# A change to a kernel

A Trainium2 kernel in Tile. Each change is traced through the code before it is run; then its result is given, and at the end why.

## The inputs

From the reference program:

~~~python
D_MODEL = 1024
BATCH = 1
SEQ = 512
DEPTH = 1
DEC_BATCH = 8
DEC_SEQ = 8
PAST_LEN = 2048
PAGE_SIZE = 128
A_HEADS = 8
A_KV_GROUPS = 2
A_HPG = A_HEADS // A_KV_GROUPS
A_HEAD_DIM = 64
A_WIDTH = A_HEADS * A_HEAD_DIM
A_KV_WIDTH = A_KV_GROUPS * A_HEAD_DIM
CMP_BLOCK = 32
CMP_STRIDE = 16
SLC_BLOCK = 64
N_SELECT = 16
WINDOW = 512
Q_BLOCK = 128
ROPE_THETA = 10000.0
FORCE_SCORE = 1e4
NEG_INF = -1e30
B_HEADS = 4
B_KEY_DIM = 128
B_VAL_DIM = 128
B_KWIDTH = B_HEADS * B_KEY_DIM
B_WIDTH = B_HEADS * B_VAL_DIM
HGRN_CHUNK = 64
D_FF = 2816
FFN_CONV = 3
EPS = 1e-6
IN_WIDTHS = (A_WIDTH, 2 * A_KV_WIDTH, 2 * A_KV_WIDTH, 2 * A_KV_WIDTH, 3 * A_HEADS,
             B_KWIDTH, B_KWIDTH, B_WIDTH, B_WIDTH, 2 * D_MODEL)
D_IN = sum(IN_WIDTHS)
kernel_name = 'nsa_hgrn2_gated_merge_convffn_step'
~~~

The reference program's inputs, by name, type and shape:

~~~text
x_prompt: float32 [1, 512, 1024]
x_sample: float32 [8, 8, 1024]
cache_cmp_kv: float32 [1, 160, 128, 2, 2, 64]
cache_slc_kv: float32 [1, 160, 128, 2, 2, 64]
page_table: int32 [8, 16]
state_win_kv: float32 [1, 8, 512, 2, 2, 64]
state_hgrn: float32 [1, 8, 4, 128, 128]
state_ffn_conv: float32 [1, 8, 2, 2816]
attn_norm_g: float32 [1, 1024]
w_in: float32 [1, 1024, 5400]
q_norm_g: float32 [1, 64]
k_norm_g: float32 [1, 3, 64]
cmp_pos_emb: float32 [1, 2, 32, 64]
cmp_w1: float32 [1, 2, 2048, 64]
cmp_w2: float32 [1, 2, 64, 64]
hgrn_lb_logits: float32 [2, 512]
hgrn_norm_g: float32 [1, 128]
w_branch: float32 [1, 1024, 1024]
w_out: float32 [1, 1024, 1024]
ffn_norm_g: float32 [1, 1024]
ffn_w_in: float32 [1, 1024, 5632]
ffn_conv_w: float32 [1, 3, 2816]
ffn_conv_b: float32 [1, 2816]
ffn_w_out: float32 [1, 2816, 1024]
~~~

## The kernel

This version passes the check below. Parts that the changes do not touch are left out, as marked.

~~~python
from contextlib import contextmanager, nullcontext
from types import SimpleNamespace
import numpy as np
import concourse.bass as bass
import concourse.tile as tile
from concourse import mybir
F32 = mybir.dt.float32
F32R = mybir.dt.float32r
I32 = mybir.dt.int32
U8 = mybir.dt.uint8
AF = mybir.ActivationFunctionType
ALU = mybir.AluOpType
AX = mybir.AxisListType.X
PSUM = bass.MemoryType.PSUM
# ... lines 15 to 20 left out
NF = 22
EPS = 1e-6
BIG = 1e30
HF = 288
NPOOL = 160
QKV_CUTS = (0, 262, 524, 786, 1048, 1304)
def shape_constants():
# ... lines 28 to 30 left out
    c["ident"] = np.eye(128, dtype=f)
# ... lines 32 to 42 left out
    bb, t = p // 64, p % 8
    nm = np.zeros((128, 4, 64), f)
    kb, kt = np.arange(64) // 8, np.arange(64) % 8
    for pr in range(4):
        ok = (kb[None, :] == 2 * pr + bb[:, None]) & (kt[None, :] <= t[:, None])
        nm[:, pr] = np.where(ok, 0, BIG)
    c["newmask"] = nm.reshape(128, -1)
    c["winmask"] = np.where(np.arange(512)[None, :] > t[:, None], 0, BIG).astype(f)
# ... lines 51 to 54 left out
    c["stack"] = (p[:, None] % 64 == np.arange(64)[None, :]).astype(f)
    c["hsum"] = ((bb[:, None] == bb[None, :]) & (g[:, None] == g[None, :]) & (t[:, None] == t[None, :])).astype(f)
# ... lines 57 to 61 left out
    for pr in range(4):
        oh[(2 * pr + bb) * 8 + t, pr, p] = 1
    c["onehot"] = oh.reshape(128, -1)
    hg = (p % 64) // 8
    c["hsel"] = np.repeat((hg[:, None] == np.arange(8)[None, :]).astype(f), 3, axis=1)
    ps = np.zeros((128, 2, 2, 2), f)
    for cx, cw in THREE:
        for r in range(2):
            ps[2 * cx + r, cw, r] = 1
    c["psel"] = ps.reshape(128, -1)
    bm = np.zeros((128, 8), f)
    bm[:64] = (np.arange(64)[:, None] // 8 == np.arange(8)[None, :])
    c["bmask"] = bm
    return c
CONST_GROUPS = {
# ... lines 77 to 83 stand in the diff
    c = shape_constants()
    off, span, parts, at = {}, {}, [], 0
    for group, names in CONST_GROUPS.items():
        start = at
        for n in names:
            off[n] = (group, at - start, c[n].shape[1])
            parts.append(c[n])
            at += c[n].shape[1]
        span[group] = (start, at)
    return np.ascontiguousarray(np.concatenate(parts, axis=1), dtype=np.float32), off, span
def level_masks():
# ... lines 95 to 109 left out
    out.append(m4.reshape(128, -1))
    return np.ascontiguousarray(np.concatenate(out, axis=1))
def rope_tables():
# ... lines 113 to 116 left out
    t = np.stack([np.concatenate([cos, cos], 1), np.concatenate([-sin, sin], 1)], axis=1)
# ... lines 118 to 121 left out
def layouts(x_prompt, x_sample, cache_cmp_kv, cache_slc_kv, page_table, state_win_kv, state_hgrn, state_ffn_conv,
# ... lines 123 to 132 left out
    for i, (lo, hi) in enumerate(zip(QKV_CUTS, QKV_CUTS[1:])):
# ... lines 134 to 145 left out
    gk = np.stack([q_norm_g[0], k_norm_g[0, 0], k_norm_g[0, 1], k_norm_g[0, 2]])
    a["gqk"] = c(np.concatenate([gk, np.roll(gk, 32, axis=1)], 0).reshape(1, 512))
# ... lines 148 to 151 left out
    a["small"] = c(np.concatenate(small, axis=1))
# ... lines 153 to 156 left out
    a["pc"] = c(cache_cmp_kv[0].reshape(NPOOL, 8, 8, 2, 2, 2, 64).transpose(4, 0, 3, 6, 2, 5, 1)
                .reshape(2, NPOOL, 128, 128))
    ks = cache_slc_kv[0]
    a["pkv"] = c(np.stack([ks[:, :, 0].transpose(0, 2, 3, 1).reshape(NPOOL, 128, 128),
                           ks[:, :, 1].reshape(NPOOL, 128, 128)], axis=2).reshape(NPOOL, 128, 256))
    a["pt"] = c(page_table.reshape(1, 128))
    sw = state_win_kv[0]
    a["wk"] = c(sw[:, :, 0].transpose(0, 2, 3, 1).reshape(4, 2, 128, 512).transpose(0, 2, 1, 3))
    a["wv"] = c(sw[:, :, 1].reshape(4, 2, 4, 128, 128).transpose(0, 3, 1, 2, 4).reshape(4, 128, 2, 512))
# ... lines 166 to 170 left out
OUTS = {
    "yT": (128, KT, T),
    "kvc": (576, 256), "kvs": (576, 256), "kvw": (512, 256),
# ... lines 174 to 177 left out
def results(o):
    y = o["yT"].transpose(2, 1, 0).reshape(T, D)
    def kv(n):
        a = o[n].reshape(-1, 2, 2, 64)
        return a[:512].reshape(1, 1, 512, 2, 2, 64), a[512:].reshape(1, 8, 8, 2, 2, 64)
    cp, cs = kv("kvc")
    sp, ss = kv("kvs")
    cv = o["conv"].transpose(2, 1, 0).reshape(18, FF)
    c = np.ascontiguousarray
    return (c(y[:512].reshape(1, 512, D)), c(y[512:].reshape(8, 8, D)), cp, cs, sp, ss,
# ... lines 188 to 190 left out
THREE = ((0, 0), (0, 1), (1, 0))
DEBUG = False
FIRST = 2
QPL = "phi"
GPL = "plo"
SQP = ()
ADP = (3, 5, 7)
NSP = 0
# ... lines 199 to 220 stand in the diff
MPE = 2
MQ = "sync"
PF = 2
PTS = 4
ZB = 3
STEPS = (4,5,6,7)
PLAN = {"A0": 2, "A1": 2, "A2": 2, "A3": 2}
# ... lines 228 to 241 stand in the diff
MHEAD = 1
MBK = 2
CHUNKS = (3, 4, 4)
NW4 = 10
class Rows:
    def __init__(self, tiles):
        self.tiles = tiles
    def __getitem__(self, at):
        p, k, *c = at
        return self.tiles[k // 4][(p, k % 4, *c)]
class Layer:
    def __init__(self, tc, a, o, tap=None):
# ... lines 254 to 262 left out
        self.nsplit = NSP
        self.pool_every = 3
        self.kv = []
        self.page_dma = None
        self.nraw = None
    def load_consts(self, pool, group, **tag):
        lo, hi = self.span[group]
        t = pool.tile([128, hi - lo], F32, name="c_" + group, **tag)
        self.nc.sync.dma_start(t, self.a["consts"][:, lo:hi])
        self.group[group] = t
    def cst(self, name, rows=128):
        group, at, n = self.off[name]
        return self.group[group][0:rows, at:at + n]
# ... lines 276 to 280 left out
    def bank(self, tag):
        pool, n, bufs = self.bank_pools[tag]
        return pool.tile([128, 512] if n == 1 else [128, n, 512], F32, name="ps_" + tag, tag=tag, bufs=bufs)
    def split(self, hi, lo, src, scale=None, eng=None):
        nc = self.nc
        if scale is None:
            self.copied = nc.scalar.copy(hi, src)
            (eng or nc.vector).tensor_tensor(lo, src, hi.bitcast(F32), op=ALU.subtract)
        else:
            nc.scalar.activation(hi, src, AF.Copy, scale=scale)
            nc.vector.scalar_tensor_tensor(lo, src, scale, hi.bitcast(F32), op0=ALU.mult, op1=ALU.subtract)
    def wload(self, dram, kt, cols, queue=None):
        raw = self.ring.tile([128, kt, cols], F32, name="wraw", tag="wraw", bufs=self.nraw)
        self.wdma = (queue or self.nc.sync).dma_start(raw, dram)
        return raw
    def wsplit(self, dram, kt, cols, place=None, raw=None):
        nc = self.nc
        if raw is None:
            raw = self.wload(dram, kt, cols)
        pool, tag, *bufs = place or (self.ring, "wsp")
        sp = pool.tile([128, 2, kt, cols], F32R, name="wsp", tag=tag, **({"bufs": bufs[0]} if bufs else {}))
        self.nsplit += 1
        self.split(sp[:, 0], sp[:, 1], raw, eng=nc.gpsimd if self.nsplit % self.pool_every == 0 else nc.vector)
        return sp
    def whalf(self, src, eng=None):
        sp = self.ring.tile([128, 2, 4, 128], F32R, name="w4", tag="w4", bufs=NW4)[:, :, 0:src.shape[1]]
        self.split(sp[:, 0], sp[:, 1], src, eng=eng)
        return sp
    def whalves(self, dram):
        raw = self.wload(dram, KT, 128)
        out = []
        for i in range(2):
            self.nsplit += 1
            out.append(self.whalf(raw[:, 4 * i:4 * i + 4], self.nc.gpsimd if self.nsplit % self.pool_every == 0 else self.nc.vector))
        return out
    def wcols(self, dram, cols):
        out = []
        for k in range(0, KT, 4):
            sp = self.wsplit(dram[:, k:k + 4], 4, cols)
            out += [sp[:, :, i] for i in range(4)]
        return out
    def gemm(self, ps, parts, n0=0, n=None):
        nc = self.nc
        todo = [(w, wk, x, xk, c) for (w, wks, x, xks) in parts for wk, xk in zip(wks, xks) for c in THREE]
        n = len(todo) if n is None else n
        for i, (w, wk, x, xk, (cw, cx)) in enumerate(todo):
            for h in range(2):
                self.last = nc.tensor.matmul(ps[:, h, 0:HF], w[wk // 4][:, cw, wk % 4] if isinstance(w, list) else w[:, cw, wk, :], (x[cx] if isinstance(x, list) else x[:, cx])[:, xk, h * HF:(h + 1) * HF],
# ... lines 329 to 349 left out
    def pool(self, name, bufs=1, side=None):
        return self.tc.tile_pool(name=name, bufs=bufs, side=side, reuse_waits="tile")
    def main(self):
# ... lines 353 to 359 left out
        self.vcf = self.kcp.tile([128, 4, 2, 128], F32, name="vcf")
        psh = self.banks("psH", lv=(2, 1), ps=(1, 3), pc=(1, 1))
# ... lines 362 to 422 left out
            nc.vector.tensor_scalar(dg[0:r, j * 128:j * 128 + r], self.cst("ident", r)[:, 0:r], rt[0:r, j:j + 1], None, op0=ALU.mult)
# ... lines 424 to 454 left out
        ps = self.bank("ps")
# ... lines 456 to 480 left out
    def tok_out(self, outs, ps, n, j, tmp_pool, tag="up", bufs=None):
# ... lines 482 to 491 left out
    def project(self, w, p, scale, tag="g"):
        ps = self.bank(tag)
# ... lines 494 to 526 left out
        nc.scalar.activation(th, z, AF.Tanh, scale=0.5)
# ... lines 528 to 546 left out
    def totals(self, p, t4, nb, tag):
        nc = self.nc
        g = nc.gpsimd
        pt = p.tile([128, nb, 4], F32, name="pt", tag="pt" + tag)
# ... lines 551 to 567 left out
        at = pb.shape[3] - 6 * m
# ... lines 569 to 572 left out
    def hgrn_chain(self, p, h, f, k, mv):
        nc, o = self.nc, self.o
        V, G = nc.vector, nc.gpsimd
# ... lines 576 to 579 left out
        Q = p.tile([128, T], F32, name="Q", tag="Qx", bufs=2)
# ... lines 581 to 583 left out
        pt, u, t4 = self.totals(p, f4, 144, "1")
# ... lines 585 to 590 left out
        V.tensor_tensor(Q_, Q, fl(pt), op=ALU.mult)
        Q = Q_
# ... lines 593 to 595 left out
        for c2 in range(2):
# ... lines 597 to 602 left out
            A = AT[:, 2 * c2:2 * c2 + 2]
# ... lines 604 to 608 left out
        Qs = Q[:, 512:576].rearrange("p (b j m) -> p b j m", j=2, m=4)
# ... lines 610 to 629 left out
        for l, m in ((1, 4), (2, 16)):
# ... lines 631 to 634 left out
            pt, u, t4 = self.totals(p, tm, nb, str(m))
# ... lines 636 to 650 left out
            Q, K = Q_, K_
# ... lines 652 to 656 left out
        ps = self.bank("ps")
        for c in range(4):
            nc.tensor.matmul(ps[0:64, c * 64:c * 64 + 64], k2[:, c, 0], q2[:, c, 1], start=c == 0, stop=True,
                             skip_group_check=True)
# ... lines 661 to 666 left out
        ps = self.bank("ps")
        for c in range(4):
            nc.tensor.transpose(ps[:, c * 128:c * 128 + 128], K[:, c * 128:c * 128 + 128], self.cst("ident"))
        nc.scalar.copy(kT.rearrange("p c k -> p (c k)"), ps)
        kS = p.tile([64, 128], F32, name="kS", tag="kS")
        ps = self.bank("ps")
        nc.tensor.transpose(ps[0:64, 0:128], Ksam, self.cst("ident"))
        nc.scalar.copy(kS, ps[0:64, 0:128])
        psu = self.bank("ps")
        S = p.tile([128, 4, 128], F32, name="S", tag="S")
        for c in range(4):
            self.last = nc.tensor.matmul(psu[:, c * 128:c * 128 + 128], kT[:, c], self.vb[:, c, x, hv], start=c == 0, stop=True,
                             skip_group_check=True)
# ... lines 680 to 684 left out
        po = self.bank("ps")
# ... lines 686 to 694 left out
        for b in range(8):
            nc.tensor.matmul(po2[:, 8 * b:8 * b + 8], s0[:, b], Qsam[:, 8 * b:8 * b + 8], start=False, stop=b == 7,
                             skip_group_check=True)
# ... lines 698 to 716 left out
        ps = self.bank("ps")
# ... lines 718 to 725 left out
    def hgrn(self, p, q):
# ... lines 727 to 734 left out
        nxt = self.hgrn_inputs(p, 0, q)
        self.cmp = None
        for h in range(4):
# ... lines 738 to 749 left out
            po = self.hgrn_chain(p, h, *nxt)
# ... lines 751 to 754 left out
            if h < 3:
                nxt = self.hgrn_inputs(p, h + 1, q)
# ... lines 757 to 770 left out
        raw = q.tile([1, 128], I32, name="praw_t", tag="cpre")
# ... lines 772 to 782 left out
        raw = q.tile([64, 2, 64], F32, name="w2raw", tag="cup")
# ... lines 784 to 789 left out
    def cmp_pos(self, q):
        nc = self.nc
        X = q.tile([128, 2, 8, 2, 2], F32R, name="Xp")
        self.split(X[:, :, :, 0], X[:, :, :, 1], self.pos)
        ps = self.bank("pc")
# ... lines 795 to 800 left out
        ps = self.bank("pc")
# ... lines 802 to 817 left out
        V = nc.vector
# ... lines 819 to 825 left out
        nc.scalar.activation(th, pre, AF.Tanh, scale=0.5)
# ... lines 827 to 837 left out
    def pages(self, q, dram, b):
        nc = self.nc
        raw = q.tile([128, 16, 128], F32, name="praw", tag="praw", bufs=2)
# ... lines 841 to 845 left out
        self.split(by_page(hi), by_page(lo), raw.rearrange("p n (x c) -> p n x c", c=8),
                   eng=nc.gpsimd if self.nsplit % 4 == 0 else nc.vector)
        return hi, lo
    def cmp_sample(self, q):
        nc = self.nc
        V = nc.vector
        todo = [(pr, j, bb) for pr in range(4) for j in range(2) for bb in range(2)]
        split = lambda pr, j, bb: [t.rearrange("p (q g) n c -> p q (g n c)", g=2) for t in self.pages(q, self.a["pc"][j], 2 * pr + bb)]
        x = split(*todo[0])
        rest = None
        for i, (pr, j, bb) in enumerate(todo):
# ... lines 857 to 874 left out
        V = nc.vector
# ... lines 876 to 886 left out
        nc.scalar.activation(th, pre, AF.Tanh, scale=0.5)
        V.scalar_tensor_tensor(pre, th, 1.0, pre, op0=ALU.add, op1=ALU.mult)
# ... lines 889 to 891 left out
        ps = self.bank("pc")[:, 0:256].rearrange("p (g x) -> p g x", g=2)
# ... lines 893 to 901 left out
    def cmp_prompt(self, p):
        nc = self.nc
        X = p.tile([128, 2, 2, 8, 64], F32R, name="Xc")
# ... lines 905 to 909 left out
                    nc.tensor.transpose(ps[0:64, i * 128:i * 128 + 128], self.kvc[:, i, at:at + 64], self.cst("ident"))
# ... lines 911 to 916 left out
        for j in range(2):
            ps = self.bank("pc")
            for k in range(8):
                nc.tensor.matmul(ps[:, 0:128], self.w1[:, 0, j, k], X[:, :, j, k], start=k == 0, stop=False,
                                 skip_group_check=True)
                nc.tensor.matmul(ps[:, 0:64], self.w1[:, 1, j, k], X[:, 0, j, k], start=False, stop=k == 7,
                                 skip_group_check=True)
# ... lines 924 to 937 left out
    def qkv(self, rings):
# ... lines 939 to 944 left out
        self.kvs = kp.tile([64, 3, 256], F32, name="kvs")
        self.qs_ = kp.tile([64, 512], F32, name="qs_")
        with self.pool("q1") as p:
# ... lines 948 to 963 left out
            def outs(b, j):
                kv, r = rows(j)
# ... lines 966 to 1002 left out
    def rotate(self, p, j, z, nh, cs, dst):
# ... lines 1004 to 1012 left out
        rr = p.tile([128, 8], F32, name="rr", tag="rr", bufs=2)
# ... lines 1014 to 1026 left out
        at = 0
# ... lines 1028 to 1031 left out
    def gate(self, p, i, d, tag, bufs=2):
        nc = self.nc
        ps = self.bank(tag)
# ... lines 1035 to 1038 left out
        nc.scalar.activation(z, z, AF.Tanh, scale=0.5)
# ... lines 1040 to 1045 left out
        self.nsplit = GNS
# ... lines 1047 to 1099 left out
    def head(self, p, g, h, ks, vs):
        nc = self.nc
        V = nc.vector
# ... lines 1103 to 1106 left out
        ps = self.bank("sa")
# ... lines 1108 to 1116 left out
        nm = p.tile([128, 3, 4], F32, name="nm", tag="nm", bufs=2)
        sm = p.tile([128, 3, 4], F32, name="sm", tag="sm", bufs=2)
# ... lines 1119 to 1124 left out
        nc.scalar.activation(sc, sc, AF.Exp, scale=-1.0)
        V.tensor_reduce(sm[:, 0], sc, axis=AX, op=ALU.add)
        sP = []
        for i in range(4):
# ... lines 1129 to 1143 left out
            for b in range(2):
                V.tensor_tensor_reduce(out=s[:, b], in0=pv[b], in1=self.cst("tri")[:, 512 - n:512], scale=1.0,
                                       scalar=3e38, op0=ALU.add, op1=ALU.min, accum_out=nm[:, 1 + b, i:i + 1])
                nc.scalar.activation(s[:, b], s[:, b], AF.Exp, scale=-1.0, bias=nm[:, 1 + b, i:i + 1],
                                     accum_out=sm[:, 1 + b, i:i + 1])
        rr = p.tile([128, 3, 4], F32, name="rr", tag="rr", bufs=2)
        V.reciprocal(rr, sm)
        V.tensor_tensor(rr, rr, self.gt[:, 0:4, hd * 3:hd * 3 + 3].rearrange("p i c -> p c i"), op=ALU.mult)
        V.tensor_tensor(rr[:, 0, 0:1], rr[:, 0, 0:1], self.cst("rowok"), op=ALU.mult)
        for i in range(4):
            nc.gpsimd.tensor_scalar(sP[i][:, 0], sP[i][:, 0], rr[:, 1, i:i + 1], 1.0, op0=ALU.mult, op1=ALU.mult)
            nc.gpsimd.tensor_scalar(sP[i][:, 1], sP[i][:, 1], rr[:, 2, i:i + 1], 1.0, op0=ALU.mult, op1=ALU.mult)
        nc.gpsimd.tensor_tensor(sc, sc, rr[:, 0].unsqueeze(2).to_broadcast([128, 4, 32]), op=ALU.mult)
        ptc = p.tile([32, 2, 512], F32R, name="ptc", tag="ptc")
        ps = self.bank("sb")
        for i in range(4):
            nc.tensor.transpose(ps[0:32, i * 128:i * 128 + 128], sc[:, i], self.cst("ident"))
        self.split(ptc[:, 0], ptc[:, 1], ps[0:32])
        po = self.bank("hp")
# ... lines 1163 to 1165 left out
        first = True
        self.tails = []
        for l in parts:
            ps = self.bank("sb")
            for n, (b, j, i) in enumerate(l):
                nc.tensor.transpose(ps[:, n * 128:n * 128 + 128], sP[i][:, b, j * 128:j * 128 + 128], self.cst("ident"))
            pt = p.tile([128, 2, 512], F32R, name="pts", tag="pts", bufs=PTS)
            self.split(pt[:, 0], pt[:, 1], ps)
            n = 0
            while n < 4:
                b, j, i = l[n]
                m = 4 - i
                for c in range(2):
                    last = nc.tensor.matmul(po[:, i * 128:512], vs[:, j, b].rearrange("p a d -> p (a d)"),
                                     pt[:, c, n * 128:(n + m) * 128], start=first, stop=False, skip_group_check=True)
                    first = False
                n += m
            self.tails.append(last)
        for c in range(2):
            nc.tensor.matmul(po, self.vcs[:, g].rearrange("p a d -> p (a d)"), ptc[:, c], start=False, stop=c == 1,
                             skip_group_check=True)
        up = p.tile([64, 512], F32, name="pup", tag="pup")
        nc.scalar.copy(up, po[64:128])
        dst = self.oa[(h % 2) * 64:(h % 2) * 64 + 64, 2 * g + h // 2, 0:512]
        V.tensor_tensor(dst, po[0:64], up, op=ALU.add)
    def merge_half(self, d):
        nc = self.nc
        at, tag = ((self.kcp, "kcf"), (self.xp, "rsb"))[d % 2]
# ... lines 1194 to 1199 left out
        with self.tc.issue_after(self.last.ins):
            ps = self.fill_bank()
            for n, (k, (cw, cx)) in enumerate((k, t) for k in range(4) for t in THREE):
                self.last = nc.tensor.matmul(ps, w[:, cw, k], self.oas0[:, cx, k], start=n == 0, stop=n == 11)
# ... lines 1204 to 1207 left out
    def first_half(self, r):
        if r[0] == 0:
            self.oas0 = self.xp.tile([128, 2, 4, HF], F32R, name="oas0", tag="hi0")
        for i in r:
            self.split(self.oas0[:, 0, i], self.oas0[:, 1, i], self.oa[:, i, 0:HF])
# ... lines 1213 to 1215 left out
    def prefetch(self, n):
        while len(self.ready) < n and self.merging < sum(PLAN.values()):
            g = self.merge_half(self.merging)
            next(g)
            self.ready.append([g, 0])
# ... lines 1221 to 1226 left out
    def fill(self, place):
        self.nfill = 0
        for i in range(PLAN.get(place, 0)):
# ... lines 1230 to 1235 left out
    def prompt(self):
        s1 = self.s1p
        with self.pool("pa") as p, self.pool("pb", 1, "right") as q:
            self.load_consts(p, "prompt")
            gates = self.gates_b(q, self.select(s1, q))
            next(gates)
            for g in range(2):
                with self.tc.issue_after(self.last.ins) if g == 0 and GB0 else nullcontext():
# ... lines 1244 to 1248 left out
            self.halves_to(None, 3)
# ... lines 1250 to 1252 left out
            self.halves_to(None, 4)
# ... lines 1254 to 1256 left out
            if ESC:
                for x in range(2):
                    with self.tc.issue_after((self.last if EAT[x] is None else self.tails[EAT[x]]).ins):
                        self.score_products(self.early[:, x], 0, self.kv[0:2], x)
        self.tap("oa", self.oa[:, :, 0:512])
    def halves_to(self, q, n):
        for i in range(len(self.kv), n):
            self.kv.append(self.half(q, 2 * (i // 4) + i % 2, i % 4 // 2))
    def half(self, q, b, y):
        n = self.nhalf % NS
        self.nhalf += 1
        if n < 2:
            raw = self.pgs[:, n]
        elif n == 2:
            raw = self.s1p.tile([128, 8, 2, 128], F32, name="praw1", tag="praw1")
        elif n == 3:
            raw = self.xp.tile([128, 8, 2, 128], F32, name="praw2", tag="hi1")
        else:
# ... lines 1275 to 1296 stand in the diff
        self.load_consts(q, "setup", tag="z", bufs=ZB)
        self.Qs = p.tile([128, 8, 64], F32, name="Qs")
        nc.gpsimd.memset(self.Qs, 0.0)
# ... lines 1300 to 1310 stand in the diff
                                self.cst("ident", 64)[:, 0:64])
        for b in range(2):
            nc.tensor.transpose(ps[:, 0, 256 + b * 64:320 + b * 64], self.kvs[:, 1 + b, 0:128],
                                self.cst("ident", 64)[:, 0:64])
        for pr in range(4):
            nc.tensor.matmul(ps[:, 1, pr * 24:pr * 24 + 24], self.cst("onehot", 64)[:, pr * 128:pr * 128 + 128],
                             self.gt[0:64, 4], start=pr == 0, stop=True, skip_group_check=True)
        for g in range(2):
            r = slice(g * 64, g * 64 + 64)
            nc.scalar.copy(self.Qs[r].rearrange("p b (x h t) -> p x h b t", x=2, h=4)[:, g],
                           ps[r, 0, 0:256].rearrange("p (h b t) -> p h b t", h=4, b=8))
        nc.scalar.copy(self.Kn.rearrange("p b t -> p (b t)"), ps[:, 0, 256:384])
        gw = q.tile([128, 4, 24], F32, name="gw")
        nc.vector.tensor_tensor(gw, ps[:, 1, 0:96].rearrange("p (a c) -> p a c", a=4),
                                self.cst("hsel").unsqueeze(1).to_broadcast([128, 4, 24]), op=ALU.mult)
        self.grow = p.tile([128, 4, 3], F32, name="grow")
        nc.vector.tensor_reduce(self.grow, gw.rearrange("p a (h c) -> p a c h", c=3), axis=AX, op=ALU.add)
    def select(self, p, q):
        nc = self.nc
        V = nc.vector
        self.sample_setup(p, q)
        yield
        pc = self.pc = p.tile([128, 4, 128], F32, name="pc")
# ... lines 1334 to 1336 left out
        ps = self.bank("g")[:, 0].rearrange("p (r c) -> p r c", r=4)
        for pr in range(4):
            for bb in range(2):
                nc.tensor.matmul(ps[64 * bb:64 * bb + 64, pr], self.Qs[:, 2 * pr + bb], self.kcf[:, pr, bb], start=pr == 0,
                                 stop=True, skip_group_check=True)
        for pr in range(4):
            V.tensor_tensor_reduce(out=pc[:, pr], in0=ps[:, pr], in1=self.cst("lastmask"), scale=1.0, scalar=3e38,
                                   op0=ALU.add, op1=ALU.min, accum_out=st[:, 0, pr:pr + 1])
            nc.scalar.activation(pc[:, pr], pc[:, pr], AF.Exp, scale=-1.0, bias=st[:, 0, pr:pr + 1],
                                 accum_out=st[:, 1, pr:pr + 1])
        V.reciprocal(st[:, 2], st[:, 1])
        V.tensor_tensor(pc, pc, st[:, 2].unsqueeze(2).to_broadcast([128, 4, 128]), op=ALU.mult)
        im = q.tile([128, 4, 32], F32, name="im", tag="ge")
        p4 = pc.rearrange("p r (s c) -> p r s c", c=4)
        V.tensor_reduce(im, p4, axis=AX, op=ALU.add)
        V.tensor_tensor(im[:, :, 1:31], im[:, :, 1:31], p4[:, :, 0:30, 3], op=ALU.add)
        yield
        ps = self.bank("g")[:, 0, 0:120].rearrange("p (r s) -> p r s", r=4)
        nc.tensor.matmul(ps, self.cst("hsum"), im[:, :, 1:31], start=True, stop=True)
# ... lines 1356 to 1358 left out
        nc.gpsimd.tensor_tensor(pc, pc, self.grow[:, :, 0:1].to_broadcast([128, 4, 128]), op=ALU.mult)
        own = self.cst("quarter").unsqueeze(1).unsqueeze(3).to_broadcast([128, 4, 4, 8])
        mine = q.tile([128, 4, 4, 8], F32, name="mine", tag="gtc")
        V.tensor_tensor(mine, sc.rearrange("p r (q i) -> p r q i", q=4), own, op=ALU.mult)
        si = q.tile([128, 4, 8], F32, name="si")
        V.tensor_reduce(si, mine.rearrange("p r q i -> p r i q"), axis=AX, op=ALU.add)
# ... lines 1365 to 1367 left out
        gt = q.tile([128, 4, 8, 30], F32, name="gtc", tag="gtc")
        V.tensor_tensor(ge, sj, si, op=ALU.is_ge)
        V.tensor_tensor(gt, sj, si, op=ALU.is_gt)
        V.tensor_tensor(ge, ge, self.cst("lower").rearrange("p (i j) -> p i j", i=8).unsqueeze(1)
                        .to_broadcast([128, 4, 8, 30]), op=ALU.mult)
        V.tensor_tensor(gt, gt, ge, op=ALU.max)
        cnt = q.tile([128, 4, 8], F32, name="cnt")
        V.tensor_reduce(cnt, gt, axis=AX, op=ALU.add)
        mine = q.tile([128, 4, 4, 8], F32, name="mine", tag="gtc")
        V.tensor_tensor(mine, cnt.unsqueeze(2).to_broadcast([128, 4, 4, 8]), own, op=ALU.mult)
        yield
        ps = self.bank("g")[:, 0, 0:128]
        nc.tensor.matmul(ps, self.cst("hsum"), mine.rearrange("p r q i -> p (r q i)"), start=True, stop=True)
        V.tensor_scalar(bm[:, :, 1:31], ps.rearrange("p (r s) -> p r s", r=4)[:, :, 0:30], 13.0, BIG, op0=ALU.is_ge,
                        op1=ALU.mult)
# ... lines 1383 to 1393 stand in the diff
        y = 4 * (x % 2)
        for bb in range(2):
            self.last = self.nc.tensor.matmul(ps[64 * bb:64 * bb + 64].rearrange("p (n c) -> p n c", n=4),
                                              self.Qs[:, 2 * pr + bb], kv[bb][:, y:y + 4, 0], start=True, stop=True)
    def scores(self, q, s, x):
        nc, pr = self.nc, s.pr
        if x % 2 == 0:
            n = 4 * pr + x
            self.halves_to(q, n + 2)
            s.kv += [self.kv[n:n + 2]]
        if pr == 0 and x < 2 and self.early is not None:
            ps = self.early[:, x]
        else:
            ps = self.bank("sc")
            self.score_products(ps, pr, s.kv[x // 2], x)
        nc.vector.tensor_tensor_reduce(
# ... lines 1410 to 1417 stand in the diff
        with self.tc.issue_after(self.last.ins):
            ps = self.bank("sm")
            for bb in range(2):
                self.last = nc.tensor.matmul(ps[64 * bb:64 * bb + 64, 0:128], self.Qs[:, 2 * pr + bb],
                                             self.Kn.rearrange("p b t -> p (b t)"), start=True, stop=True)
        for br, at, col in ((0, 2048, 4), (1, 2112, 6)):
# ... lines 1424 to 1448 stand in the diff
        S, nm, sm, rr = s.S, s.nm, s.sm, s.rr
# ... lines 1450 to 1560 stand in the diff
                    for r in range(2):
                        nc.scalar.copy(self.oa[r * 64:r * 64 + 64, 2 * g:2 * g + 2, c0:c0 + 16]
                                       .rearrange("p h (b t) -> p h b t", b=2), pg[:, r])
                if pr < 3:
                    with self.tc.issue_after(self.last.ins):
                        self.scores(q, nxt, 3)
        self.tap("oas", self.oa[:, :, 512:576])
    def merge(self):
        nc, a = self.nc, self.a
        V = nc.vector
# ... lines 1571 to 1573 left out
        with self.pool("mg") as p:
            for d, n in MBG:
                mb = p.tile([128, n, HF], F32, name="mb0", tag=f"mb{d}")
                getattr(nc, MBQ).dma_start(mb, self.gbd[d:d + n, :, 1, 0:HF].rearrange("d p c -> p d c"))
                for i in range(n):
                    self.split(self.m[:, 0, d + i, 0:HF], self.m[:, 1, d + i, 0:HF], mb[:, i], scale=0.5)
            self.begin_out(0)
            oas = p.tile([128, 2, 4, HF], F32R, name="oas")
            for i in range(4):
                self.split(oas[:, 0, i], oas[:, 1, i], self.oa[:, i, HF:T])
            for d in range(KT):
                tm = p.tile([128, 2, HF], F32, name="tm", tag="tm", bufs=TMB)
# ... lines 1586 to 1592 stand in the diff
                V.scalar_tensor_tensor(tm[:, 0], tm[:, 0], 1.0, ps, op0=ALU.add, op1=ALU.mult)
                nc.gpsimd.tensor_tensor(tm[:, 1], tm[:, 1], tm[:, 0], op=ALU.add)
                self.split(self.m[:, 0, d, HF:T], self.m[:, 1, d, HF:T], tm[:, 1], scale=0.5)
            for d in range(1, NE):
                self.begin_out(d)
    def out_half(self, ps, w, h):
        todo = [(k, t) for k in range(KT) for t in THREE]
        for n, (k, (cw, cx)) in enumerate(todo):
            self.last = self.nc.tensor.matmul(ps[:, h, 0:HF], w[k // 4][:, cw, k % 4], self.m[:, cx, k, h * HF:h * HF + HF],
                                              start=n == 0, stop=n == len(todo) - 1)
    def begin_out(self, d):
        w = self.whalves(self.a["wO"][d])
        ps = self.bank("g")
        self.out_half(ps, w, 0)
        self.begun.append((ps, w))
    def out_proj(self):
        tc, nc, a = self.tc, self.nc, self.a
        V = nc.vector
# ... lines 1611 to 1613 left out
        with self.pool("op", 2, "right") as p:
            acc = self.acc = self.fp.tile([128, T], F32, name="acc")
            for d in range(KT):
# ... lines 1617 to 1629 left out
                self.split(self.h2[:, 0, d], self.h2[:, 1, d], x2, scale=self.small[:, 8 + d:9 + d])
# ... lines 1631 to 1636 left out
    def rms2(self):
        nc = self.nc
        ps = self.bank("g")
        for x in range(2):
            nc.tensor.matmul(ps[:, x, 0:HF], self.cst("ones"), self.acc[:, x * HF:(x + 1) * HF], start=True, stop=True)
        nc.scalar.activation(self.halves(self.rs2), ps[:, :, 0:HF], AF.Sqrt, bias=self.eps, scale=1.0 / D)
        nc.vector.reciprocal(self.rs2, self.rs2)
    def moving(self, p, X, Y, last):
        nc = self.nc
        V, G = nc.vector, nc.gpsimd
        e = V if last else G
# ... lines 1648 to 1650 left out
        self.split(X[:, 0, 0:2], X[:, 1, 0:2], Y[:, :, 0:HF])
# ... lines 1652 to 1654 left out
        self.split(X[:, 0, 3:7], X[:, 1, 3:7], ts)
        self.split(X[:, 0, 2], X[:, 1, 2], H(1, 1), scale=-1.0)
    def down_weights(self, q, c0, m, early=False):
# ... lines 1658 to 1660 left out
        raw = []
        for i in (1, 0):
            t = self.ring.tile([128, 2, 4, 128], F32, name="wraw", tag="wraw", bufs=self.nraw)
            nc.sync.dma_start(fl(t), dram[i][:, :, c0:c0 + m])
            raw.append(fl(t))
        (a, c), (b, d) = ((t[:, 0], t[:, 1]) for t in raw)
        s13, s24 = (fl(self.ring.tile([128, 2, 4, 128], F32, name="wsum", tag="wsum", bufs=2)) for _ in range(2))
        V, G = nc.vector, nc.gpsimd
# ... lines 1669 to 1684 left out
    def down(self, p, n, c0, g, nxt):
        nc = self.nc
        V, G = nc.vector, nc.gpsimd
        m = len(g)
        end = c0 + m == NF // 2
        def product(ps, w, x, first, js=range(m)):
            for j in js:
                for cw, cx in THREE:
                    self.last = nc.tensor.matmul(ps, w[:, cw, j], g[j][:, cx, x], start=first and j == 0 and (cw, cx) == (0, 0),
                                                 stop=j == m - 1 and (cw, cx) == THREE[2], skip_group_check=True)
        half = lambda name: p.tile([128, HF], F32, name=name, tag=name, bufs=2)
        def finish(q, w, pc, vv, za, zb, y):
            product(pc, w["s4"], 2, False)
            V.tensor_tensor(za[:, HF:T], vv, pc, op=ALU.subtract)
            for i, z in enumerate((za, zb)):
# ... lines 1700 to 1702 left out
        if end:
            for ps, x, i in ((A[:, 0], "a", 0), (A[:, 1], "s2", 5), (B[:, 0], "s1", 3), (B[:, 1], "d", 6)):
                product(ps[:, 0:HF], nxt[x], i, True, range(m - 1))
            begun = (0,)
        for q in range(4):
            w = nxt
# ... lines 1709 to 1712 left out
            if q:
                A, B = self.bank("g"), self.bank("g")
            pa, pb, pc, pd = (t[:, h, 0:HF] for t in (A, B) for h in range(2))
# ... lines 1716 to 1718 left out
            nc.scalar.copy(t, pa)
            product(pb, w["s2"], 5, True, js)
            vv = half("vv")
# ... lines 1722 to 1736 left out
            if q < 3:
                nxt = self.down_weights(q + 1, c0, m)
            rest = (q, w, pc, vv, za, zb, y)
        finish(*rest)
    def ffn(self):
        tc, nc, a, o = self.tc, self.nc, self.a, self.o
        V = nc.vector
        cst = self.gp.tile([128, NF, 16], F32, name="cst")
# ... lines 1745 to 1748 left out
        with self.pool("ff", 2) as p:
            Y, ready, c0 = None, [], 0
            plan = list(CHUNKS)
            for i in range(NF):
# ... lines 1753 to 1756 left out
                if due or i == NF - 1:
                    nxt = self.down_weights(0, c0, plan[0], not due)
# ... lines 1759 to 1771 left out
        V = nc.vector
# ... lines 1773 to 1777 left out
        ps = self.bank("g")
# ... lines 1779 to 1797 left out
        ps = self.bank("g")
# ... lines 1799 to 1820 left out
~~~

## The check

Each version is built for the chip and then run in the instruction-level simulator with its race detector on. The run must end, and the outputs must be finite and agree with the reference within bounds. A version can fail by a data race, a semaphore race, a deadlock, NaN or inf, wrong values, a read of memory that it has not written, or a refusal by the build. The simulator fills memory that was never written with NaN and refuses most reads of bytes that still belong to an earlier tile. Tile gives a tile its slot at its first write; tiles of one tag take their slots in the order in which the code first writes them, while other ready work may be reordered; a deadlock over slots is found when the kernel is built. The race detector takes semaphore waits and drains, with what follows from them, as order. Queue order serves between TensorE's matmuls and transposes, except in the row-tile case below; on another engine it does not order a compute instruction's write after an earlier compute instruction's read, whatever the distance. It also counts as data races, when nothing orders them, two engines on one PSUM bank and 32-partition quadrant, reads included; two matmuls from different row tiles of one tiling mode into one bank and quadrant; and two Pool instructions in which different Q7 cores both read or both write the same 16 partitions, the cores being counted from each operand's start partition. A wait on an engine's compute instruction covers its earlier compute instructions. Most reads of SBUF or PSUM bytes last written under another tensor's name are refused, padding included.

## Change 1, to the kernel above

~~~diff
--- before.py
+++ after.py
@@ -77,7 +77,7 @@
     "base": ["ident", "ones", "bmask", "psel"],
     "prompt": ["tri", "cmask", "rowok"],
     "select": ["lastmask", "hsum", "quarter", "lower"],
-    "sample": ["newmask", "winmask", "stack"],
+    "sample": ["newmask", "winmask"],
     "setup": ["onehot", "hsel"],
 }
 def const_blob():
@@ -199,22 +199,17 @@
 POSAT = 1
 KVO = 3
 WQ = "sync"
-NRAW = 2
+NRAW = 4
 NXT = {1: (0,), 3: (1,)}
 CSTEP = ((0,0,1,2),(1,1,1,2),(1,1,1,2),(1,1,1,1))
 GA = (0,0,1,2,4)
 OBR = 4
 WARM = 0
-NS = 6
-PRE = 6
-KW0 = 0
+NS = 10
 NE = 2
 MBG = ((0, 6), (6, 2))
 MBQ = "sync"
 WMB = 5
-SB = 1
-MKL = 1
-WR = 1
 GB0 = 0
 GNS = 1
 TMB=5
@@ -228,14 +223,10 @@
 BAT = {}
 EAT = (None, None)
 LOOK = 1
-DSC = 5
-VAF = 0
 MLQ = "gpsimd"
 MWQ = "sync"
 MSQ = "gpsimd"
 FH = -1
-VS = 2
-WAX = 3
 FHI = 3
 ESC = 1
 UB = ("g1", "sm")
@@ -1275,22 +1266,10 @@
             raw = q.tile([128, 8, 2, 128], F32, name="praw", tag="praw", bufs=NS - 4)
         self.load_pages(raw.rearrange("p n k c -> p n (k c)"), self.a["pkv"], b * 16 + y * 8, 8)
         return raw
-    def four(self, q, raw, kv, y):
-        sp = q.tile([128, 2, 4, 128], F32R, name="psp", tag="psp", bufs=8)
-        self.nsplit += 1
-        self.split(sp[:, 0], sp[:, 1], raw[:, 4 * y:4 * y + 4, kv], eng=self.nc.gpsimd if self.nsplit % 5 in (0, 2, 4) else self.nc.vector)
-        return sp
     def window_raw(self, q, dram):
         raw = q.tile([128, 2, 512], F32, name="nraw", tag="nraw", bufs=NRAW)
         getattr(self.nc, WQ).dma_start(raw, dram)
         return raw
-    def window(self, q, raw):
-        out = []
-        for bb in range(2):
-            sp = q.tile([128, 2, 512], F32R, name="nsp", tag="nsp", bufs=2)
-            self.split(sp[:, 0], sp[:, 1], raw[:, bb])
-            out.append(sp)
-        return out
     def sample_setup(self, p, q):
         nc = self.nc
         self.load_consts(p, "select")
@@ -1300,11 +1279,9 @@
         qd = q.tile([64, 4, 2, 64], F32, name="qsd", tag="ge")
         nc.vector.tensor_copy(qd, self.qs_.rearrange("p (g h d) -> p h g d", g=2, h=4))
         self.Kn = p.tile([128, 2, 64], F32, name="Kn")
-        self.Vn = p.tile([128, 2, 128], F32R, name="Vn")
-        vn = q.tile([128, 128], F32, name="vn", tag="gtc")
+        self.Vn = p.tile([128, 128], F32, name="Vn")
         for b in range(2):
-            nc.scalar.copy(vn[b * 64:b * 64 + 64], self.kvs[:, 1 + b, 128:256])
-        self.split(self.Vn[:, 0], self.Vn[:, 1], vn)
+            nc.scalar.copy(self.Vn[b * 64:b * 64 + 64], self.kvs[:, 1 + b, 128:256])
         ps = self.bank("g")
         for h in range(4):
             nc.tensor.transpose(ps[:, 0, h * 64:h * 64 + 64], qd[:, h].rearrange("p g d -> p (g d)"),
@@ -1383,11 +1360,11 @@
         yield
     def pair_start(self, p, pr):
         nc = self.nc
-        s = SimpleNamespace(pr=pr, kv=[], vv={}, kw=None)
+        s = SimpleNamespace(pr=pr, kv=[], first=[True, True])
         s.S = p.tile([128, 2688], F32, name="sS", tag="sS", bufs=2)
         s.nmp = p.tile([128, 7], F32, name="nmp", tag="nmp", bufs=2)
         s.nm = p.tile([128, 2], F32, name="nm", tag="nm", bufs=2)
-        s.sm = p.tile([128, 2], F32, name="sm", tag="sm", bufs=2)
+        s.sm = p.tile([128, 3], F32, name="sm", tag="sm", bufs=2)
         s.rr = p.tile([128, 2], F32, name="rr", tag="rr", bufs=2)
         return s
     def score_products(self, ps, pr, kv, x):
@@ -1410,8 +1387,6 @@
             out=s.S[:, x * 512:x * 512 + 512].rearrange("p (s c) -> p s c", c=64), in0=ps.rearrange("p (s c) -> p s c", c=64),
             in1=self.bm[:, pr, 8 * x:8 * x + 8].unsqueeze(2).to_broadcast([128, 8, 64]), scale=1.0,
             scalar=3e38, op0=ALU.add, op1=ALU.min, accum_out=s.nmp[:, x:x + 1])
-    def vsplit(self, q, s, x):
-        s.vv[x] = [self.four(q, s.kv[x // 2][bb], 1, x % 2) for bb in range(2)]
     def scores_new(self, q, s):
         nc, pr = self.nc, s.pr
         V = nc.vector
@@ -1424,25 +1399,17 @@
             V.tensor_tensor_reduce(out=s.S[:, at:at + 64], in0=ps[:, br * 64:br * 64 + 64],
                                    in1=self.cst("newmask")[:, pr * 64:pr * 64 + 64], scale=1.0, scalar=3e38, op0=ALU.add,
                                    op1=ALU.min, accum_out=s.nmp[:, col:col + 1])
-        kw = s.kw or self.window_raw(q, self.a["wk"][pr])
         ps = self.bank("sc")
         for bb in range(2):
-            self.last = nc.tensor.matmul(ps[64 * bb:64 * bb + 64], self.Qs[:, 2 * pr + bb], kw[:, bb], start=True, stop=True)
+            self.last = nc.tensor.matmul(ps[64 * bb:64 * bb + 64], self.Qs[:, 2 * pr + bb], self.kw[pr][:, bb], start=True, stop=True)
         return ps
     def softmax_cached(self, s):
         nc = self.nc
         V = nc.vector
         S, nm, sm, rr = s.S, s.nm, s.sm, s.rr
-        self.least = V.tensor_reduce(nm[:, 0:1], s.nmp[:, 0:5], axis=AX, op=ALU.min)
-        nc.scalar.activation(S[:, 0:2112], S[:, 0:2112], AF.Exp, scale=-1.0, bias=nm[:, 0:1], accum_out=sm[:, 0:1])
-        V.reciprocal(rr[:, 0:1], sm[:, 0:1])
-        V.tensor_tensor(rr[:, 0:1], rr[:, 0:1], self.grow[:, s.pr, 1:2], op=ALU.mult)
-        for x in range(5):
-            c = slice(x * 512, min(x * 512 + 512, 2112))
-            if x < DSC:
-                V.tensor_scalar(S[:, c], S[:, c], rr[:, 0:1], None, op0=ALU.mult)
-            else:
-                nc.gpsimd.tensor_scalar(S[:, c], S[:, c], rr[:, 0:1], 1.0, op0=ALU.mult, op1=ALU.mult)
+        V.tensor_reduce(nm[:, 0:1], s.nmp[:, 0:5], axis=AX, op=ALU.min)
+        for i, c in enumerate((slice(0, 1024), slice(1024, 2112))):
+            nc.scalar.activation(S[:, c], S[:, c], AF.Exp, scale=-1.0, bias=nm[:, 0:1], accum_out=sm[:, i:i + 1])
     def softmax_window(self, s, ps):
         nc = self.nc
         V = nc.vector
@@ -1450,111 +1417,97 @@
         V.tensor_tensor_reduce(out=S[:, 2176:2688], in0=ps, in1=self.cst("winmask"), scale=1.0, scalar=3e38, op0=ALU.add,
                                op1=ALU.min, accum_out=s.nmp[:, 5:6])
         V.tensor_reduce(nm[:, 1:2], s.nmp[:, 5:7], axis=AX, op=ALU.min)
-        nc.scalar.activation(S[:, 2112:2688], S[:, 2112:2688], AF.Exp, scale=-1.0, bias=nm[:, 1:2], accum_out=sm[:, 1:2])
-        V.reciprocal(rr[:, 1:2], sm[:, 1:2])
-        V.tensor_tensor(rr[:, 1:2], rr[:, 1:2], self.grow[:, s.pr, 2:3], op=ALU.mult)
-        nc.gpsimd.tensor_scalar(S[:, 2112:2688], S[:, 2112:2688], rr[:, 1:2], 1.0, op0=ALU.mult, op1=ALU.mult)
-    def by_key(self, p, srcs):
+        nc.scalar.activation(S[:, 2112:2688], S[:, 2112:2688], AF.Exp, scale=-1.0, bias=nm[:, 1:2], accum_out=sm[:, 2:3])
+        V.tensor_tensor(sm[:, 1:2], sm[:, 0:1], sm[:, 1:2], op=ALU.add)
+        V.reciprocal(rr, sm[:, 1:3])
+        V.tensor_tensor(rr, rr, self.grow[:, s.pr, 1:3], op=ALU.mult)
+    def by_key(self, p, srcs, eng=None):
         nc = self.nc
         ps = self.bank("tr").rearrange("p (a b) -> p a b", a=4)
         n = len(srcs)
         for i, sl in enumerate(srcs):
             self.last = nc.tensor.transpose(ps[:, i], sl, self.cst("ident"))
-        pt = p.tile([128, 4, 2, 2, 64], F32R, name="pt", tag="pt", bufs=2)
-        self.split(pt[:, 0:n, :, 0], pt[:, 0:n, :, 1], ps[:, 0:n].rearrange("p n (b r) -> p n b r", b=2))
+        pt = p.tile([128, 4, 128], F32, name="pt", tag="pt", bufs=3)
+        if eng is None:
+            self.copied = nc.scalar.copy(pt[:, 0:n], ps[:, 0:n])
+        else:
+            self.copied = eng.tensor_copy(pt[:, 0:n], ps[:, 0:n])
         return pt
-    def av(self, s, pt, i, v):
+    def av(self, s, branch, pt, v, r=slice(0, 128)):
         for bb in range(2):
-            self.last = self.nc.tensor.matmul(s.po[:, bb], pt[:, i, bb].rearrange("p a r -> p (a r)"), v[bb],
-                                              start=s.first, stop=False, skip_group_check=True)
-            s.first = False
+            self.last = self.nc.tensor.matmul(s.po[64 * bb:64 * bb + 64, branch], pt[r, 64 * bb:64 * bb + 64], v[bb][r],
+                                              start=s.first[bb], stop=False, skip_group_check=True)
+            s.first[bb] = False
     def key_cached(self, p, s, x):
-        return self.by_key(p, [s.S[:, (4 * x + i) * 128:(4 * x + i + 1) * 128] for i in range(4)])
+        return self.by_key(p, [s.S[:, (4 * x + i) * 128:(4 * x + i + 1) * 128] for i in range(4)], self.nc.vector if x % 2 else None)
     def av_cached(self, s, pt, x):
         for i in range(4):
-            self.av(s, pt, i, [s.vv[x][bb][:, :, i] for bb in range(2)])
+            self.av(s, 0, pt[:, i], [kv[:, 4 * (x % 2) + i, 1] for kv in s.kv[x // 2]])
     def sample(self):
         nc = self.nc
+        V = nc.vector
         with self.pool("ring2") as q, self.pool("sa", 1, "right") as p:
-            kw = {}
-            for i in range(PRE - 3):
-                self.halves_to(q, 4 + i)
-                if i == KW0:
-                    kw[0] = self.window_raw(q, self.a["wk"][0])
-                    self.load_consts(p, "sample")
+            self.halves_to(q, 4)
+            self.kw, wv = {0: self.window_raw(q, self.a["wk"][0])}, {}
+            self.load_consts(p, "sample")
+            self.halves_to(q, 6)
+            wv[0] = self.window_raw(q, self.a["wv"][0])
+            self.kw[1] = self.window_raw(q, self.a["wk"][1])
+            self.halves_to(q, NS)
             if FHI < 4:
                 self.first_half(range(FHI, 4))
             nxt = self.pair_start(p, 0)
             for x in range(4):
                 self.scores(q, nxt, x)
-                if x < VS:
-                    self.vsplit(q, nxt, x)
                 self.fill(f"S{x}")
             for pr in range(4):
                 s = nxt
-                s.kw = kw.get(pr)
                 psw = self.scores_new(q, s)
                 self.softmax_cached(s)
-                vc = p.tile([128, 2, 2, 128], F32R, name="vc", tag="vc")
-                self.split(vc[:, :, 0], vc[:, :, 1], self.vcf[:, pr])
-                with self.tc.issue_after(self.least.ins) if VAF and pr == 0 else nullcontext():
-                    for x in range(4):
-                        if x not in s.vv:
-                            self.vsplit(q, s, x)
                 self.softmax_window(s, psw)
-                s.po = self.bank("po").rearrange("p (a b) -> p a b", a=2)
-                s.first = True
+                s.po = self.bank("po")[:, 0:384].rearrange("p (a b) -> p a b", a=3)
                 self.fill(f"A{pr}")
                 if pr < 3:
                     nxt = self.pair_start(p, pr + 1)
-                pts, keyed = {}, {}
+                pts = {}
                 with self.tc.issue_after(self.last.ins) if MBK else nullcontext():
                     for x in range(MBK):
                         pts[x] = self.key_cached(p, s, x)
-                        keyed[x] = self.copied
                 self.fill(f"B{pr}")
                 for x in range(4):
-                    if x in pts:
-                        pt = pts[x]
-                    else:
-                        pt = self.key_cached(p, s, x)
-                        keyed[x] = self.copied
+                    pt = pts[x] if x in pts else self.key_cached(p, s, x)
                     with self.tc.issue_after(self.last.ins) if x == 0 else nullcontext():
                         self.av_cached(s, pt, x)
                     if x in NXT and pr < 3:
                         with self.tc.issue_after(self.last.ins):
                             for y in NXT[x]:
                                 self.scores(q, nxt, y)
-                        for y in NXT[x]:
-                            self.vsplit(q, nxt, y)
-                if WR:
-                    rw = self.window_raw(q, self.a["wv"][pr])
-                if SB:
-                    pt = self.by_key(p, [self.pc[:, pr], s.S[:, 2048:2176]])
-                    keyed[4] = self.copied
-                with self.tc.issue_after(keyed[WAX].ins) if WAX >= 0 else nullcontext():
-                    vw = self.window(q, rw if WR else self.window_raw(q, self.a["wv"][pr]))
-                if not SB:
-                    pt = self.by_key(p, [self.pc[:, pr], s.S[:, 2048:2176]])
-                self.av(s, pt, 0, [vc[:, bb] for bb in range(2)])
-                self.av(s, pt, 1, [self.Vn] * 2)
+                    if x % 2:
+                        self.halves_to(q, min(16, NS + 4 * pr + x + 1))
+                if pr < 3:
+                    wv[pr + 1] = self.window_raw(q, self.a["wv"][pr + 1])
+                if pr < 2:
+                    self.kw[pr + 2] = self.window_raw(q, self.a["wk"][pr + 2])
+                pt = self.by_key(p, [self.pc[:, pr], s.S[:, 2048:2176]])
+                self.av(s, 2, pt[:, 0], [self.vcf[:, pr, bb] for bb in range(2)])
+                for b in range(2):
+                    self.av(s, b, pt[:, 1], [self.Vn] * 2, slice(64 * b, 64 * b + 64))
                 pt = self.by_key(p, [s.S[:, 2176 + 128 * i:2304 + 128 * i] for i in range(4)])
                 self.keyed_last = self.copied
                 for i in range(4):
-                    self.av(s, pt, i, [vw[bb][:, :, i * 128:i * 128 + 128] for bb in range(2)])
+                    self.av(s, 1, pt[:, i], [wv[pr][:, bb, i * 128:i * 128 + 128] for bb in range(2)])
                 self.fill(f"C{pr}")
-                t1 = p.tile([128, 2, 256], F32, name="t1", tag="pt", bufs=2)
-                t1c = nc.scalar.copy(t1, s.po)
+                t1 = p.tile([128, 128], F32, name="t1", tag="t1", bufs=2)
+                V.tensor_scalar(t1, s.po[:, 0], s.rr[:, 0:1], None, op0=ALU.mult)
+                V.scalar_tensor_tensor(t1, s.po[:, 1], s.rr[:, 1:2], t1, op0=ALU.mult, op1=ALU.add)
+                t1c = V.tensor_tensor(t1, s.po[:, 2], t1, op=ALU.add)
                 with self.tc.issue_after(t1c.ins):
                     self.prepare(LOOK + 1)
                 if pr < 3:
                     with self.tc.issue_after(self.last.ins):
                         self.scores(q, nxt, 2)
                 ps = self.bank("tr")
-                for bb in range(2):
-                    for x in range(2):
-                        self.last = nc.tensor.matmul(ps[:, bb * 64:bb * 64 + 64], t1[:, bb, x * 128:x * 128 + 128], self.cst("stack"),
-                                                     start=bb == 0 and x == 0, stop=bb == 1 and x == 1, skip_group_check=True)
+                self.last = nc.tensor.transpose(ps[:, 0:128], t1, self.cst("ident"))
                 c0 = 512 + 16 * pr
                 for g in range(2):
                     pg = ps[g * 64:g * 64 + 64, 0:128].rearrange("p (b x h r t) -> p x r h b t", b=2, x=2, h=2, r=2)[:, g]
@@ -1586,7 +1539,7 @@
                 getattr(nc, MQ).dma_start(tm, self.gbd[d].rearrange("p a (b c) -> p b a c", b=2)[:, 1])
                 ps = self.bank("g")[:, 0, 0:HF]
                 w = self.wload(a["wBr"][d][:, 0:4], 4, 128)
-                with self.tc.issue_after(self.keyed_last.ins) if MKL else nullcontext():
+                with self.tc.issue_after(self.keyed_last.ins):
                     w = self.wsplit(None, 4, 128, (p, "wm", WMB), raw=w)
                 for n, (k, (cw, cx)) in enumerate((k, t) for k in range(4) for t in THREE):
                     nc.tensor.matmul(ps, w[:, cw, k], oas[:, cx, k], start=n == 0, stop=n == 11)
~~~

### Trace

**Step 1. Hunks in order.**
- `CONST_GROUPS["sample"]` loses `stack`.
- `NRAW` 2→4 (tag `nraw`), `NS` 6→10 (tag `praw`, bufs 2→6), and flags that the new code no longer reads are removed in two hunks.
- `four` and `window` are removed (tags `psp`, `nsp`).
- `Vn` becomes F32 [128,128], written directly by ScalarE.
- `pair_start` gains `first=[True, True]`, and `sm` becomes [128,3].
- `vsplit` is removed.
- `scores_new` reads `self.kw[pr]`.
- `softmax_cached` runs two Exps with no scaling. `softmax_window` forms `rr` for both branches.
- `by_key` gives `pt` F32 [128,4,128], bufs 3, copied by ACT or DVE.
- `av` writes `po[64*bb:.., branch]` with an operand row slice `r`.
- `sample` changes the load order, makes `po` three branches of 128 columns, combines them in `t1` on DVE, and replaces the `stack` matmuls by a transpose.
- `merge` makes `issue_after` unconditional.

**Step 2. Removed names.** `cst("stack")` was used only in the deleted matmuls among printed lines. `self.least` and `vc` lose their readers too. `MKL` was 1, so the last hunk changes nothing.

**Step 3. `nraw` slots.** Write order: kw0, wv0, kw1, then in pr=0 wv1 and kw2, in pr=1 wv2 and kw3, in pr=2 wv3. With 4 slots:
- kw2 is the fifth tile and needs kw0 free. kw0's last read is `scores_new` at the head of pr=0.
- wv2 takes wv0 or kw1, both finished by the head of pr=1.
- kw3 takes the other of the two.
- wv3 needs kw2 or wv1, both finished by the head of pr=2.

Every reader precedes the reuse in code order, so no cycle forms.

**Step 4. Page halves.** `n = nhalf % 10`. Halves 0–3 and 10–13 use the four fixed places, halves 4–9 use `praw`, and halves 14 and 15 use `praw` again.
- pr=0, x=1: `halves_to(min(16, 10+0+2)=12)` loads halves 10 and 11 into `self.pgs[:, 0]` and `[:, 1]`. These hold halves 0 and 1, which are `s.kv[0]`, last read by `av_cached` at x=1, written just before the load.
- pr=0, x=3: `halves_to(14)` loads halves 12 and 13 over halves 2 and 3, after `av_cached` x=3.
- pr=1, x=1: `halves_to(16)` loads halves 14 and 15 into the slots of halves 4 and 5, whose last read is that same x=1.

Could a score matmul read a half already overwritten? `scores(nxt, 2)` for pair 2 reads `kv[10:12]`, loaded in pr=0 and never overwritten. The access history of `pgs` puts the DMA after the TensorE reads.

**Step 5. Space.**
- `praw`: 8·2·128·4 = 8 KiB, +4 slots = +32 KiB.
- `nraw`: 4 KiB, +2 slots = +8 KiB.
- Removed from `ring2`: `psp` 8×4 KiB = 32 KiB and `nsp` 2×4 KiB = 8 KiB. The net change is 0.
- Pool `sa`: `pt` goes from 2×4 KiB to 3×2 KiB, `vc` (2 KiB) is gone, and `t1` adds 1 KiB.

The total shrinks.

**Step 6. Softmax values.** The Exps write `sm[:,0]` and `sm[:,1]`, and the window Exp writes `sm[:,2]`. `sm[:,1] = sm0 + sm1`, `rr = 1/sm[:,1:3]`, multiplied by `grow[:, pr, 1:3]`. This matches the old columns 1 and 2. All three columns are written before they are read. `pc` already carries `grow[..., 0:1]`, and branch 2 is added unscaled, which is consistent.

**Step 7. Written-bits of `po`.** The first `av` issues bb=0 with start=True on partitions 0–63 and bb=1 with start=True on partitions 64–127. The Trainium skill, "PSUM — Partial Sum Buffer", states that the first flag clears the bits of the whole bank only on the quadrants written. The two groups therefore do not disturb each other. Branch 2 (columns 256:384) and branch 1 (columns 128:256) first arrive without the flag onto cleared bits and overwrite, and later matmuls add. `first` is fresh for each pair.

**Step 8. New-key values.** `S[:, 2048:2176]` transposed puts the cached-branch new keys on `pt` partitions 0–63 and the window-branch new keys on 64–127. `Vn[b*64:...]` holds `kvs[:, 1+b, 128:256]`. So b=0 goes to branch 0 and b=1 to branch 1, matching `rr[:,0]` and `rr[:,1]`. The arithmetic holds.

**Step 9. Row tiles in that loop.** The code is `self.av(s, b, pt[:, 1], [self.Vn] * 2, slice(64 * b, 64 * b + 64))`. Unrolled for pr=0, with K=64 and M=64:
- b=0, bb=0: operands from partition 0, output `po[0:64, 0]`.
- b=0, bb=1: operands from partition 0, output `po[64:128, 0]`.
- b=1, bb=0: operands from partition 64, output `po[0:64, 1]`.
- b=1, bb=1: operands from partition 64, output `po[64:128, 1]`.

The Trainium skill, "TensorE: Matmul & The Clock Gate", says the row tile follows the operands' start partition. The first and third matmuls are therefore row tiles 0 and 64 of one 64×64 tiling mode. Both write the single `po` bank (columns 0:128 and 128:256 of 512) on quadrants 0 and 1. The second and fourth do the same on quadrants 2 and 3.

Does anything order them? All four read the same `pt`, filled by one ScalarE copy, and the same `Vn`. The wait on that copy falls before the first matmul, and no other engine's result enters between them. Two TensorE instructions get queue order only, and the check excludes queue order across row tiles. The Trainium skill, "PSUM — Partial Sum Buffer", states that different row tiles may not use one bank at once and that software must synchronise them. No semaphore or drain stands in the printed loop.

The old code contracted over all 128 partitions in a single `av(s, pt, 1, ...)` and had no such pair. This is a PSUM bank conflict, present on every schedule, first at pr=0.

**Step 10. Remaining places.**
- `by_key`: each `tr` bank is read by one engine only, either ACT or DVE. The DVE copy writes F32 to SBUF, which is legal.
- `t1`: each DVE instruction has one PSUM tensor input, and its SBUF inputs start at partition 0. Tile tracks the read-after-write on `t1`.
- Final transpose: `t1` rows are (bb, 64 rows) and its columns are 128 values, so `ps[value, bb*64+row]`. This is the layout the `stack` matmuls produced and the one `pg` expects.
- Dtypes: the F32×F32 matmuls with M=64 have the same operand form as `score_products`, and their outputs are fp32 with N=128, within one bank.
- `pt` with 3 slots: `pts[0]` and `pts[1]` are held. x=2 takes the third slot, and x=3 waits on `av_cached` x=0, which is earlier in code order.

**Step 11. Weighing.** Slots, space, written-bits and values all close. The one fault found is the pair of matmuls from row tiles 0 and 64 into the same `po` bank and quadrants, with only queue order between them. It does not depend on timing and is met in the first pair of `sample`. A build refusal at an unprinted check ranks well below it. The forecast is a data race on PSUM.

Verdict before the run: it fails with a data race (chance of passing: 10 in 100).

### Result

The version failed with a data race.

~~~text
PsumBankConflict: PSUM bank conflict (core 0): PE WRITE(ps_po_7457) and the earlier PE WRITE(ps_po_7457) both use PSUM bank 3, partitions 0-31, and nothing orders them: the earlier instruction is PE instruction #3656 and engine PE is only synchronized with PE instructions through #3639. PSUM collision: two Tensor Engine matmuls from different row tiles (stationary operands at SBUF partitions 0 and 64, tiling mode 64x64) write the same PSUM bank quadrant (partitions 0-63 and 0-63) without ordering. The PE array runs different row tiles of one tiling mode concurrently; on trn2 this is NRT error 1004 (PSUM_COLLISION) at 4 or more fp32 columns per matmul and silently wrong sums at 1-2 columns.
Prior Instruction I-7684 :  PE Matmult out=[dt.float32@ps_po_7457_set:[[512, 64], [1, 128]]] in=[dt.float32@Vn_6569_set:[[128, 64], [1, 128]], dt.float32@pt_7680_set+128:[[512, 64], [1, 64]]] start_tensor_calc=False stop_tensor_calc=False tile_size=(64, 64) tile_position=(0, 0) 
Current Instruction I-7686 :  PE Matmult out=[dt.float32@ps_po_7457_set+128:[[512, 64], [1, 128]]] in=[dt.float32@Vn_6569_set+8192:[[128, 64], [1, 128]], dt.float32@pt_7680_set+32896:[[512, 64], [1, 64]]] start_tensor_calc=False stop_tensor_calc=False tile_size=(64, 64) tile_position=(64, 0) 
~~~

## Trying a fix

Step 9 found this fault. I-7684 and I-7686 are its first and third matmuls: `Vn` and `pt` rows 0 and 64, tile positions (0, 0) and (64, 0), outputs `po[0:64, 0]` and `po[0:64, 1]` in bank 3. The engine is synchronized only through #3639, before #3656.

~~~diff
--- before.py
+++ after.py
@@ -1280,7 +1280,8 @@
         nc.vector.tensor_copy(qd, self.qs_.rearrange("p (g h d) -> p h g d", g=2, h=4))
         self.Kn = p.tile([128, 2, 64], F32, name="Kn")
-        self.Vn = p.tile([128, 128], F32, name="Vn")
+        self.Vn = p.tile([128, 2, 128], F32, name="Vn")
+        nc.gpsimd.memset(self.Vn, 0.0)
         for b in range(2):
-            nc.scalar.copy(self.Vn[b * 64:b * 64 + 64], self.kvs[:, 1 + b, 128:256])
+            nc.scalar.copy(self.Vn[b * 64:b * 64 + 64, b], self.kvs[:, 1 + b, 128:256])
         ps = self.bank("g")
         for h in range(4):
@@ -1492,5 +1493,5 @@
                 self.av(s, 2, pt[:, 0], [self.vcf[:, pr, bb] for bb in range(2)])
                 for b in range(2):
-                    self.av(s, b, pt[:, 1], [self.Vn] * 2, slice(64 * b, 64 * b + 64))
+                    self.av(s, b, pt[:, 1], [self.Vn[:, b]] * 2)
                 pt = self.by_key(p, [s.S[:, 2176 + 128 * i:2304 + 128 * i] for i in range(4)])
                 self.keyed_last = self.copied
~~~

Every `av` now contracts over 128 rows from partition 0, so `po` sees one row tile. The zero half of each `Vn[:, b]` cancels the other branch's keys, whose exponentials are finite. `Vn` grows from 512 bytes to 1 KiB per partition, its size before the change. Tile orders the memset before both copies. The remaining risk is a second fault that the bank conflict hid, in the page reuse or the new output path. Chance of passing: 85 in 100.

The patched version passed the check.

The run confirms that the four new-key matmuls over 128 rows leave no conflict that the check finds; the patched version was not run on a chip. The patch cures the fault without adding a wait between the matmuls. It gives up the 64-row contraction and the whole saving in the size of `Vn`, which is back at 1 KiB per partition. The parameter `r` of `av` stays with no caller that sets it. The memset and the new operand were tested only together.

## Why change 1 failed

The rule stands in the Trainium skill, "PSUM — Partial Sum Buffer": two TensorE writes from different row tiles of one tiling mode must not use one bank and quadrant at once, and software must order them. Disjoint columns do not help. Before the change `self.av(s, pt, 1, [self.Vn] * 2)` contracted over all 128 partitions, in one row tile.

By that page a chip is harmed too: at 128 fp32 columns per matmul, overlapping writes raise error 1004 (not run).

The trace in hindsight. Step 9 decided it. It unrolled the `av` loop and named the pair that the message reports. The message does not print `pr`, so "first at pr=0" is likely rather than shown.

Step 4 rested on left-out lines: `load_pages` and the allocation of `self.pgs` are not printed. The build refusal that step 11 ranked below the race is ruled out, since the version built and reached the simulator. The patched version retains the slot order, `first` flags and `t1` combination of steps 3, 4, 6, 7 and 10, so those hold in the simulator. No second fault showed behind the first.

To carry over. When a change slices matmul operands to fewer than 128 partitions at different start partitions, such as 0 and 64, check whether different row tiles of one tiling mode write the same PSUM bank and quadrant with no semaphore wait or drain between them, because queue order does not separate them even at disjoint columns. A zero-padded operand over all 128 partitions keeps the matmuls in one row tile.
